# A change to a kernel

A Trainium2 kernel in Tile for eight cores. Each change is traced through the code before it is run; then its result is given, and at the end why.

## The inputs

From the reference program:

~~~python
D_MODEL = 1024
BATCH = 1
SEQ = 1024
DEPTH = 1
CHUNK = 64
EPS = 1e-6
SB_HEADS = 8
SB_HEAD_DIM = 64
SB_WIDTH = SB_HEADS * SB_HEAD_DIM
SB_BLOCK = 128
DN_HEADS = 4
DN_HEAD_DIM = 128
DN_WIDTH = DN_HEADS * DN_HEAD_DIM
CONV_WIDTH = 4
DN_CHUNK = CHUNK
ADA_SCALE = 0.3
IN_SIZES = [SB_WIDTH] * 4 + [DN_WIDTH] * 4 + [DN_HEADS] * 2 + [D_MODEL] * 2
IN_COLS = sum(IN_SIZES)
IN_SPLITS = [int(s) for s in np.cumsum(IN_SIZES)[:-1]]
kernel_name = "hybrid_stickbreak_gated_deltanet_block"
_drawn_inputs = setup_float32
def setup_float32(seed: int = 0) -> dict:
    key = jax.random.key(0)
    ks = jax.random.split(key, 16)
    f32 = jnp.float32
    D = D_MODEL
    nrm = lambda k, shape, s: jax.random.normal(k, shape, f32) * s
    dt = jnp.exp(jax.random.uniform(ks[10], (DEPTH, DN_HEADS), f32, math.log(1e-3), math.log(1e-1)))
    return {
        "x": nrm(ks[0], (BATCH, SEQ, D), 1.0),
        "c": nrm(ks[1], (BATCH, D), 1.0),
        "ada_w": nrm(ks[2], (DEPTH, D, 3 * D), ADA_SCALE * D ** -0.5),
        "ada_b": nrm(ks[3], (DEPTH, 3 * D), 0.02),
        "norm_g": 1.0 + nrm(ks[4], (DEPTH, D), 0.02),
        "w_in": nrm(ks[5], (DEPTH, D, IN_COLS), D ** -0.5),
        "sb_q_g": 1.0 + nrm(ks[6], (DEPTH, SB_HEAD_DIM), 0.02),
        "sb_k_g": 1.0 + nrm(ks[7], (DEPTH, SB_HEAD_DIM), 0.02),
        "conv_w": nrm(ks[8], (DEPTH, CONV_WIDTH, 3 * DN_WIDTH), CONV_WIDTH ** -0.5),
        "dn_a_log": jnp.log(jax.random.uniform(ks[9], (DEPTH, DN_HEADS), f32, 1.0, 16.0)),
        "dn_dt_bias": dt + jnp.log(-jnp.expm1(-dt)),
        "dn_norm_g": 1.0 + nrm(ks[11], (DEPTH, DN_HEAD_DIM), 0.02),
        "w_branch_sb": nrm(ks[12], (DEPTH, SB_WIDTH, D), SB_WIDTH ** -0.5),
        "w_branch_dn": nrm(ks[13], (DEPTH, DN_WIDTH, D), DN_WIDTH ** -0.5),
        "w_out": nrm(ks[14], (DEPTH, D, D), D ** -0.5),
    }
def setup_float32(seed=0):
    import zlib
    import numpy as np
    out = dict(_drawn_inputs(seed))
    spreads = {}
    factors = {'ada_b': 6.337,
     'norm_g': 8.0,
     'sb_q_g': 8.0,
     'sb_k_g': 8.0,
     'dn_a_log': 6.049,
     'dn_dt_bias': 2.745,
     'dn_norm_g': 8.0}
    for name, (base, spread) in spreads.items():
        noise = np.random.default_rng([zlib.crc32(name.encode()), seed]).standard_normal(out[name].shape)
        drawn = base * np.exp(spread * noise) if base else spread * noise
        out[name] = __import__('jax').numpy.asarray(drawn.astype(out[name].dtype))
    for name, factor in factors.items():
        out[name] = (out[name] * factor).astype(out[name].dtype)
    return out
def setup_inputs():
    return {k: jnp.asarray(v).astype(jnp.bfloat16) for k, v in setup_float32(0).items()}
~~~

## The kernel

This version passes the check below. Parts that the changes do not touch are left out, as marked.

~~~python
import numpy as np
import ml_dtypes
import concourse.bass as bass
from concourse import mybir
F32 = mybir.dt.float32
BF = mybir.dt.bfloat16
AF = mybir.ActivationFunctionType
OP = mybir.AluOpType
AX = mybir.AxisListType
GROUPS = [list(range(8))]
P = 128
def input_shard_spec():
    ax = ("core_a", "core_b", "hbm")
    return {"ada_w": (None, None, ax), "ada_b": (None, ax)}
def _consts():
    i = np.arange(P)
    ident = (i[:, None] == i[None, :]).astype(np.float32)
    masks = []
    for l in range(7):
        b = 1 << l
        same = (i[:, None] // (2 * b)) == (i[None, :] // (2 * b))
        low = ((i[:, None] // b) % 2 == 1) & ((i[None, :] // b) % 2 == 0)
# ... lines 23 to 27 left out
    selk = np.zeros((P, 64), np.float32)
    selk[0:64] = 1.0 / 64
    selq = np.zeros((P, 1), np.float32)
# ... lines 31 to 35 left out
def kernel(tc, ins, outs):
# ... lines 37 to 41 left out
    half = pid % 2
# ... lines 43 to 46 left out
    NB = cbf.shape[1]
    with tc.sbuf_pool(name="sb", bufs=1) as sb, tc.sbuf_pool(name="wk", bufs=2) as wk, \
            tc.psum_pool(name="ps", bufs=1) as psp:
        def psA(shape, dt=F32, name="ps"):
            return psp.tile(shape, dt, tag="bankA", bufs=4, name=name)
        def psZ(shape, dt=F32, name="ps"):
            return psp.tile(shape, dt, tag="bankZ", bufs=2, name=name)
        def psW(shape, dt=F32, name="ps"):
            return psp.tile(shape, dt, tag="bankW", bufs=1, name=name)
        def psC(shape, dt=F32, name="ps"):
            return psp.tile(shape, dt, tag="bankC", bufs=1, name=name)
        def T(shape, dt, name, tag=None):
            return sb.tile(shape, dt, name=name, tag=tag or name)
        ACT = mybir.EngineType.Activation
        SP = mybir.EngineType.SP
        PE = mybir.EngineType.PE
        DVE = mybir.EngineType.DVE
        def gather(dst, src, **pat):
            with tc.collective(replica_groups=GROUPS, shared_outs=[dst], sems=1) as cc:
                (recv,) = cc.sems
                inc = cc.remote_dma_broadcast_einops(dst, src, remote_sem=recv, **pat)
                cc.wait_inc(recv, inc, acquire=[dst])
        AGP = dict(repeat="R p f -> S p R f")
# ... lines 70 to 82 left out
        xt = [T([P, 1024], BF, f"xt{i}") for i in range(9)]
# ... lines 84 to 86 left out
        sm = T([15, P], BF, "sm")
# ... lines 88 to 98 left out
        wdn = T([P, 8, 3, P], BF, "wdn")
        cfs = T([P, 3 * P], F32, "cfs")
        wsb = T([P, 8, 4, 64], BF, "wsb")
# ... lines 102 to 118 left out
        ident = cb[:, 0:P]
        onesb = cb[:, P:2 * P]
        trilb = cb[:, 2 * P:3 * P]
        msk = [cb[:, (3 + l) * P:(4 + l) * P] for l in range(7)]
        sbmask = cb[:, 10 * P:10 * P + 1024]
        selk = cb[:, 18 * P:18 * P + 64]
        selq = cb[:, 18 * P + 64:18 * P + 65]
# ... lines 126 to 128 left out
        eps = T([P, 1], F32, "eps")
        nc.vector.memset(eps[:], 1e-6)
        mhalf = T([P, 8], F32, "mhalf")
# ... lines 132 to 137 left out
        ss = T([P, 10], F32, "ss")
        rs = T([P, 10], F32, "rs")
        nc.vector.memset(ss[:], 1.0)
        mod = T([P, 4, 8], F32, "mod")
        hm = T([P, 8, 516], BF, "hm")
        ho = T([P, 8, 512], BF, "ho")
        hw = T([P, 8, P], BF, "hw")
        def sqstat(eng, i):
            junk = wk.tile([P, 1024], BF, name="junk", tag="w", bufs=2)
            if eng == 0:
                nc.scalar.activation(junk[:], xt[i][:], AF.Square, accum_out=ss[:, i:i + 1])
            else:
                nc.vector.tensor_tensor_reduce(out=junk[:], in0=xt[i][:], in1=xt[i][:], scale=1.0, scalar=0.0,
                                               op0=OP.mult, op1=OP.add, accum_out=ss[:, i:i + 1])
        def rstd(lo, hi):
            nc.scalar.activation(rs[:, lo:hi], ss[:, lo:hi], AF.Ln, bias=eps[:], scale=1.0 / 1024)
            nc.scalar.activation(rs[:, lo:hi], rs[:, lo:hi], AF.Exp, scale=-0.5)
        def prange(m, pst, xs, dst, base, dve=1):
            tp = pst([P, 2, 512], BF, name="tp")
            for kk_ in range(2):
                k = 2 * m + kk_
                for q in range(4):
                    nc.tensor.transpose(tp[:, kk_, q * P:(q + 1) * P], xs[q][:, k * P:(k + 1) * P], ident)
            for kk_ in range(2):
                k = 2 * m + kk_
                if kk_ == 0:
                    nc.vector.tensor_scalar(out=dst[:, k, base:base + 512], in0=tp[:, kk_, :], scalar1=mod[:, 1, k:k + 1],
                                            scalar2=mod[:, 0, k:k + 1], op0=OP.mult, op1=OP.add)
                else:
                    nc.scalar.activation(dst[:, k, base:base + 512], tp[:, kk_, :], AF.Identity, scale=mod[:, 1, k:k + 1], bias=mod[:, 0, k:k + 1])
        xo = T([P, 1024], BF, "xo")
        xhh = T([3, 1024], BF, "xhh")
        gqk = T([64, 1], F32, "gqk")
        gb = T([P, 1024], F32, "gb")
        beta = T([P, 4], F32, "beta")
        av = T([P, 4], F32, "av")
        ea = T([P, 1], F32, "ea")
        t0 = T([P, 4], F32, "t0")
        t1 = T([P, 4], F32, "t1")
        t2 = T([P, 4], F32, "t2")
# ... lines 178 to 181 left out
        E = T([P, 4, P], BF, "E")
        Em = T([P, 4, P], BF, "Em")
        eg = T([P, 512], F32, "eg")
        ec = T([P, 3, 4], F32, "ec")
        pT = [T([P, 516], BF, f"pT{s}") for s in range(3)]
        cT = [T([P, 512], BF, f"cT{s}") for s in range(3)]
        qT, kT, vT = cT
# ... lines 189 to 191 left out
        rk = T([P, 4], F32, "rk")
        rq = T([P, 4], F32, "rq")
        rqh = T([P, 4], F32, "rqh")
        bb = T([P, 4], F32, "bb")
        br = T([P, 4], F32, "br")
        be = T([P, 4], F32, "be")
        kS = T([64, 1024], BF, "kS")
        qS = T([64, 1024], BF, "qS")
        zS = T([P, 8, 64], BF, "zS")
        rqs = T([P, 8], F32, "rqs")
        vzf = T([P, 8, P], BF, "vzf")
        def bc(a):
            return a.unsqueeze(2).broadcast_to([P, 4, P])
# ... lines 205 to 210 left out
        ce = T([P, 8], F32, "ce")
        nc.scalar.activation(ce[:], sm1T[:, 8:16], AF.Exp, scale=-1.0)
        nc.vector.tensor_scalar_add(ce[:], ce[:], 1.0)
        nc.vector.reciprocal(ce[:], ce[:])
        scb = T([P, 8], BF, "scb")
        nc.vector.tensor_mul(scb[:], ce[:], sm1T[:, 8:16])
        mp = psA([P, 3])
        for j in range(3):
            for k in range(8):
                nc.tensor.matmul(mp[:, j:j + 1], ada[:, k, j * P:(j + 1) * P], scb[:, k:k + 1], start=(k == 0), stop=(k == 7))
        mloc = T([P, 3], F32, "mloc")
        nc.vector.tensor_tensor(out=mloc[:], in0=mp[:], in1=sm1T[:, 16:19], op=OP.add)
        mall = T([P, 8, 3], F32, "mall")
        gather(mall[:], mloc[:], **AGP)
        mcol = mall[:].rearrange("p r f -> p (r f)")
        nc.vector.tensor_copy(wzb[0:1, 0, 0:1], mloc[0:1, 0:1])
        late_loads()
        warm = psA([P, 384], name="warm")
        for k in range(12):
            nc.tensor.matmul(warm[:], ident, ada[:, k % 8, :], start=True, stop=True)
        sqstat(0, 0)
        sqstat(1, 1)
        sqstat(0, 2)
        sqstat(1, 3)
        rstd(0, 4)
        for i in (0, 1, 3):
            nc.vector.tensor_scalar_mul(xt[i][:], xt[i][:], rs[:, i:i + 1])
        nc.gpsimd.tensor_scalar(out=xt[2][:], in0=xt[2][:], scalar1=rs[:, 2:3], scalar2=0.0, op0=OP.mult, op1=OP.add)
        junkh = wk.tile([3, 1024], BF, name="junkh", tag="w", bufs=2)
        nc.scalar.activation(junkh[:], xh[:], AF.Square, accum_out=ss[0:3, 9:10])
        rstd(9, 10)
        nc.vector.tensor_copy(mod[:, 0, :], mcol[:, 0:8])
        nc.vector.scalar_tensor_tensor(out=mod[:, 1, :], in0=mcol[:, 8:16], scalar=1.0, in1=ng, op0=OP.add, op1=OP.mult)
        for m in range(4):
            prange(m, psA, xt[0:4], hm, 4)
        nc.vector.tensor_scalar_mul(xhh[:], xh[:], rs[0:3, 9:10])
        nc.vector.tensor_scalar_mul(mod[:, 2:4, :], mod[:, 0:2, :], halfm[:])
        zbs = []
        for g in range(2):
            zb = psZ([P, 2, 136], name="zb")
            for c in range(2):
                cc_ = 2 * g + c
                for k in range(8):
                    nc.tensor.matmul(zb[:, c, :], hm[:, k, 4 + P * cc_:4 + P * (cc_ + 1)], wzb[:, k, :], start=(k == 0), stop=(k == 7))
            zbs.append(zb)
        tph = psW([P, 8, 4], BF)
        for k in range(8):
            nc.tensor.transpose(tph[:, k, 0:3], xhh[:, k * P:(k + 1) * P], ident[0:3, 0:3])
        smq = psC([P, 16], BF)
        nc.tensor.transpose(smq[:, 0:15], sm[:], ident[0:15, 0:15])
        smT = T([P, 15], F32, "smT")
        nc.vector.tensor_copy(smT[:], smq[:, 0:15])
        dg = T([P, 12, P], BF, "dg")
        for s in (1, 0, 2):
            for j in range(4):
                n = 3 * j + s
                nc.gpsimd.tensor_scalar(out=dg[:, n, :], in0=ident, scalar1=smT[:, n:n + 1], scalar2=0.0, op0=OP.mult, op1=OP.add)
        for g in range(2):
            nc.vector.tensor_copy(zf[:, 2 * g:2 * g + 2, :], zbs[g][:])
        ba = zf[:, :, 128:136]
        nc.vector.tensor_copy(beta[:], ba[:, :, bass.ds(head, 1)].rearrange("p c o -> p (c o)"))
        nc.vector.tensor_copy(av[:], ba[:, :, bass.ds(head + 4, 1)].rearrange("p c o -> p (c o)"))
        nc.gpsimd.tensor_copy(adf[:], adt[:])
        pps = {}
        def proj(s):
            pp = psA([P, 512])
            for k in range(8):
                nc.tensor.matmul(pp[:], wdn[:, k, s, :], hm[:, k, 4:516], start=(k == 0), stop=(k == 7))
            pps[s] = pp
        def pcopy(s):
            nc.vector.tensor_copy(pT[s][:, 4:516], pps[s][:])
        def conv(s):
            cp = psA([P, 512])
            for j in range(4):
                nc.tensor.matmul(cp[:], dg[:, 3 * j + s, :], pT[s][:, 1 + j:513 + j], start=(j == 0), stop=(j == 3))
            pps[s] = cp
        def act(s):
            sg = wk.tile([P, 512], F32, name="sgc", tag="t512", bufs=3)
            nc.scalar.activation(sg[:], pps[s][:], AF.Tanh, scale=0.5)
            nc.vector.scalar_tensor_tensor(out=cT[s][:], in0=sg[:], scalar=1.0, in1=pps[s][:], op0=OP.add, op1=OP.mult)
        proj(1)
        nc.scalar.activation(beta[:], beta[:], AF.Exp, scale=-1.0)
        nc.scalar.activation(ea[:], adf[:, 0:1], AF.Exp)
        nc.vector.tensor_scalar_add(av[:], av[:], adf[:, 1:2])
        nc.vector.tensor_scalar_mul(t0[:], av[:], -1.0)
        nc.vector.tensor_tensor(out=t0[:], in0=t0[:], in1=av[:], op=OP.min)
        nc.scalar.activation(t1[:], t0[:], AF.Exp)
        for k in range(8):
            nc.vector.tensor_scalar(out=hm[:, k, 1:4], in0=tph[:, k, 0:3], scalar1=mod[:, 3, k:k + 1],
                                    scalar2=mod[:, 2, k:k + 1], op0=OP.mult, op1=OP.add)
        nc.vector.tensor_scalar_add(t2[:], t1[:], 1.0)
        nc.scalar.activation(t3[:], t2[:], AF.Ln)
        nc.scalar.preload_act_table_set("exp_and_others")
        sqstat(0, 4)
        sqstat(0, 5)
        pcopy(1)
        halo = psC([P, 3, 4])
        for s in range(3):
            for k in range(8):
                nc.tensor.matmul(halo[:, s, 0:3], wdn[:, k, s, :], hm[:, k, 1:4], start=(k == 0), stop=(k == 7))
        proj(0)
        nc.vector.tensor_scalar_add(t0[:], t2[:], -1.0)
        nc.vector.tensor_sub(t0[:], t1[:], t0[:])
        nc.vector.reciprocal(t2[:], t2[:])
        nc.vector.tensor_mul(t0[:], t0[:], t2[:])
        for s in (1, 0, 2):
            nc.vector.tensor_copy(pT[s][:, 1:4], halo[:, s, 0:3])
        conv(1)
        nc.vector.tensor_add(t3[:], t3[:], t0[:])
        nc.vector.scalar_tensor_tensor(out=t3[:], in0=av[:], scalar=0.0, in1=t3[:], op0=OP.max, op1=OP.add)
        nc.vector.tensor_scalar(out=ld[:], in0=t3[:], scalar1=ea[:], scalar2=-1.0, op0=OP.mult, op1=OP.mult)
        for c in range(4):
            nc.vector.tensor_scalar_mul(trl[:, c, :], trif, ld[:, c:c + 1])
        trlf = trl[:].rearrange("p c i -> p (c i)")
        pcopy(0)
        proj(2)
        act(1)
        gp_ = psA([P, 4, P], name="gps")
        for c in range(4):
            nc.tensor.matmul(gp_[:, c, :], trl[:, c, :], strf, start=True, stop=True)
        sqk = wk.tile([P, 512], BF, name="sqk", tag="b512", bufs=3)
        nc.vector.tensor_tensor(out=sqk[:], in0=kT[:], in1=kT[:], op=OP.mult)
        nc.scalar.activation(E[:], gp_[:], AF.Exp)
        gcol = psC([P, 3, 4], name="gcol")
        for n, m_ in enumerate((trif, strf, onef)):
            nc.tensor.matmul(gcol[:, n, :], m_, ld[:], start=True, stop=True)
        nc.scalar.activation(ec[:], gcol[:], AF.Exp)
        sqstat(0, 6)
        kqn = psW([P, 2, 4], name="kqn")
        for c in range(4):
            nc.tensor.matmul(kqn[:, 0, c:c + 1], sqk[:, c * P:(c + 1) * P], onesb[:, 0:1], start=True, stop=True)
        conv(0)
        kk = psA([P, 4, P], name="kk")
        for c in range(4):
            nc.tensor.matmul(kk[:, c, :], kT[:, c * P:(c + 1) * P], kT[:, c * P:(c + 1) * P], start=True, stop=True)
        nc.vector.tensor_scalar_add(beta[:], beta[:], 1.0)
        nc.vector.reciprocal(beta[:], beta[:])
        nc.vector.tensor_scalar_add(rk[:], kqn[:, 0, :], 4e-6)
        nc.gpsimd.tensor_tensor(out=rk[:], in0=rk[:], in1=mhalf[:, 0:4], op=OP.pow)
        pcopy(2)
        act(0)
        conv(2)
        nc.vector.scalar_tensor_tensor(out=br[:], in0=beta[:], scalar=0.5, in1=rk[:], op0=OP.mult, op1=OP.mult)
        nc.vector.scalar_tensor_tensor(out=bb[:], in0=br[:], scalar=2.0, in1=rk[:], op0=OP.mult, op1=OP.mult)
        nc.vector.tensor_mul(be[:], ec[:, 0, :], bb[:])
        M = T([P, 4, P], BF, "M")
        for c in range(4):
            nc.vector.scalar_tensor_tensor(out=M[:, c, :], in0=kk[:, c, :], scalar=bb[:, c:c + 1], in1=E[:, c, :], op0=OP.mult, op1=OP.mult)
        nc.gpsimd.tensor_tensor(out=Em[:], in0=E[:], in1=trilb.unsqueeze(1).broadcast_to([P, 4, P]), op=OP.mult)
        B = [T([P, 4, P], BF, f"B{l}") for l in range(7)]
        for l in range(7):
            eng = nc.vector if l < 1 else nc.gpsimd
            eng.tensor_tensor(out=B[l][:], in0=M[:], in1=msk[l].unsqueeze(1).broadcast_to([P, 4, P]), op=OP.mult)
        sqstat(0, 7)
        act(2)
        sgz = wk.tile([P, 4, P], F32, name="sgz", tag="t512", bufs=3)
        nc.scalar.activation(sgz[:], zf[:, :, 0:128], AF.Tanh, scale=0.5)
        sqstat(0, 8)
        nc.scalar.preload_act_table_set("natural_log_exp_and_others")
        def p_xhat():
            nc.vector.tensor_scalar(out=rs[:, 4:9], in0=ss[:, 4:9], scalar1=1.0 / 1024, scalar2=1e-6, op0=OP.mult, op1=OP.add)
            nc.gpsimd.tensor_tensor(out=rs[:, 4:9], in0=rs[:, 4:9], in1=mhalf[:, 0:5], op=OP.pow)
            nc.gpsimd.tensor_scalar(out=xo[:], in0=xt[8][:], scalar1=rs[:, 8:9], scalar2=0.0, op0=OP.mult, op1=OP.add)
            nc.vector.tensor_mul(gqk[:], smT[0:64, 12:13], smT[0:64, 13:14])
        def p_xhat2(i):
            nc.vector.tensor_scalar_mul(xt[i][:], xt[i][:], rs[:, i:i + 1])
        sbs = {}
        def p_qk(src, base, ofs):
            qk = psZ([P, 512], name="qk")
            for k in range(8):
                nc.tensor.matmul(qk[:], wsb[:, k, 0:2, :].rearrange("p a c -> p (a c)"), src[:, k, base:base + 512], start=(k == 0), stop=(k == 7))
            sqs = wk.tile([P, 512], BF, name="sqs", tag="b512", bufs=3)
            nc.scalar.activation(sqs[:], qk[:], AF.Square)
            sbs["qk"], sbs["sqs"] = qk, sqs
        def p_norm(ofs):
            qk, sqs = sbs["qk"], sbs["sqs"]
            kns = psZ([64, 512], name="kns")
            nc.tensor.matmul(kns[:], selk, sqs[:], start=True, stop=True)
            qns = psW([P, 4], name="qns")
            for c in range(4):
                nc.tensor.matmul(qns[:, c:c + 1], sqs[:, c * P:(c + 1) * P], selq, start=True, stop=True)
            rks = wk.tile([64, 512], F32, name="rks", tag="t512", bufs=3)
            rqt = wk.tile([P, 4], F32, name="rqt")
            nc.scalar.copy(qS[:, bass.ds(ofs * 512, 512)], qk[64:128, :])
            nc.scalar.activation(rks[:], kns[:], AF.Ln, bias=eps[0:64])
            nc.scalar.activation(rqt[:], qns[:], AF.Ln, bias=eps[:])
            nc.scalar.activation(rks[:], rks[:], AF.Exp, scale=-0.5)
            nc.scalar.activation(rqt[:], rqt[:], AF.Exp, scale=-0.5)
            nc.vector.tensor_scalar_mul(rqs[:, bass.ds(ofs * 4, 4)], rqt[:], -0.125)
            nc.vector.scalar_tensor_tensor(out=kS[:, bass.ds(ofs * 512, 512)], in0=qk[0:64, :], scalar=gqk[:], in1=rks[:], op0=OP.mult, op1=OP.mult)
        def p_vz(src, base, ofs, c):
            if c == 0:
                sbs["vz"] = psC([P, 4, P], name="vz")
            vz = sbs["vz"]
            for k in range(8):
                nc.tensor.matmul(vz[:, c, :], src[:, k, base + P * c:base + P * (c + 1)], wsb[:, k, 2:4, :].rearrange("p a c -> p (a c)"), start=(k == 0), stop=(k == 7))
            if c == 3:
                nc.scalar.copy(vzf[:, bass.ds(ofs * 4, 4), :], vz[:])
        osb = T([P, 8, 64], BF, "osb")
        sgm = T([P, 16, P], BF, "sgm")
        st = {}
        def p_sig():
            nc.scalar.preload_act_table_set("sigmoid_and_others")
            sgs = wk.tile([P, 8, 64], F32, name="sgs", tag="t512", bufs=3)
            nc.scalar.activation(sgs[:], vzf[:, :, 64:128], AF.Sigmoid)
            nc.gpsimd.tensor_tensor(out=zS[:], in0=vzf[:, :, 64:128], in1=sgs[:], op=OP.mult)
        def p_z(j, a):
            n = P * (j + 1)
            if a == 0:
                st[j] = wk.tile([P, 1032], F32, name="kp", tag="kp", bufs=3)
                nc.gpsimd.memset(st[j][:, n:n + 1], 1.0)
            m = min(512, n - a)
            z = psZ([P, 512], name="z")
            nc.tensor.matmul(z[:, 0:m], qS[:, j * P:(j + 1) * P], kS[:, a:a + m], start=True, stop=True)
            nc.scalar.activation(st[j][:, a:a + m], z[:, 0:m], AF.Sigmoid, scale=rqs[:, j:j + 1])
        def p_scan(j, hi):
            n = P * (j + 1)
            lo = max(0, hi - 256)
            kp = st[j]
            nc.vector.tensor_tensor_scan(out=kp[:, lo:hi][:, ::-1], data0=kp[:, lo:hi][:, ::-1], data1=sbmask[:, 1024 - n + lo:1024 - n + hi][:, ::-1],
                                         initial=kp[:, hi:hi + 1], op0=OP.mult, op1=OP.max)
            if lo == 0:
                w = wk.tile([P, 1024], BF, name="w", tag="w")
                nc.gpsimd.tensor_tensor(out=w[:, 0:n], in0=kp[:, 1:n + 1], in1=kp[:, 0:n], op=OP.subtract)
                st[j, "w"] = w
        def p_wt(j):
            w = st[j, "w"]
            wtp = psW([P, 8, P], BF, name="wtp")
            for b in range(j + 1):
                nc.tensor.transpose(wtp[:, b, :], w[:, b * P:(b + 1) * P], ident)
            wT = wk.tile([P, 8, P], BF, name="wT")
            for a in range(0, j + 1, 4):
                e = min(a + 4, j + 1)
                nc.scalar.copy(wT[:, a:e, :], wtp[:, a:e, :])
            st[j, "wT"] = wT
        def p_ov(j):
            wT = st[j, "wT"]
            ov = psA([P, 64], name="ov")
            for b in range(j + 1):
                nc.tensor.matmul(ov[:], wT[:, b, :], vzf[:, b, 0:64], start=(b == 0), stop=(b == j))
            nc.vector.tensor_mul(osb[:, j, :], ov[:], zS[:, j, :])
        def p_hw(m):
            tp = psW([P, 2, P], BF, name="tpo")
            for q in range(2):
                nc.tensor.transpose(tp[:, q, :], xo[:, (2 * m + q) * P:(2 * m + q + 1) * P], ident)
            for q in range(2):
                k = 2 * m + q
                nc.scalar.activation(hw[:, k, :], tp[:, q, :], AF.Identity, scale=mod[:, 1, k:k + 1], bias=mod[:, 0, k:k + 1])
        def p_mg(g, c):
            if c == 0:
                sbs["mg"] = psC([P, 4, P], name="mg")
            mg = sbs["mg"]
            for k in range(8):
                nc.tensor.matmul(mg[:, c, :], wm[g][:, k, c * P:(c + 1) * P], hw[:, k, :], start=(k == 0), stop=(k == 7))
            if c == 3:
                nc.scalar.activation(sgm[:, 4 * g:4 * g + 4, :], mg[:], AF.Sigmoid)
        mine = (hm, 4, half)
        oth = (ho, 0, 1 - half)
        Q = [lambda: p_qk(*mine), p_xhat, lambda: p_vz(*mine, 0), lambda: p_norm(half)]
        Q += [lambda c=c: p_vz(*mine, c) for c in (1, 2, 3)]
        Q += [lambda i=i: p_xhat2(i) for i in range(4, 8)]
        Q += [lambda m=m: prange(m, psZ, xt[4:8], ho, 0) for m in range(4)]
        Q += [lambda: p_qk(*oth), lambda: p_vz(*oth, 0), lambda: p_norm(1 - half)]
        Q += [lambda c=c: p_vz(*oth, c) for c in (1, 2, 3)]
        Q += [p_sig]
        mgs = [(lambda g=g, c=c: p_mg(g, c)) for g in range(4) for c in range(4)]
        hws = [lambda m=m: p_hw(m) for m in range(4)]
        def fr(j):
            n = P * (j + 1)
            zs_ = [lambda a=a: p_z(j, a) for a in range(0, n, 512)][::-1]
            zs_ = [lambda a=a: p_z(j, a) for a in range(0, n, 512)]
            return zs_ + [lambda h=h: p_scan(j, h) for h in range(n, 0, -256)]
        order = [7, 6, 5, 4, 3, 2, 1, 0]
        sbq = []
        for n_, j in enumerate(order):
            sbq += fr(j)
            if n_ >= 1:
                sbq.append(lambda j=order[n_ - 1]: p_wt(j))
            if n_ >= 2:
                sbq.append(lambda j=order[n_ - 2]: p_ov(j))
        sbq += [lambda: p_wt(order[7]), lambda: p_ov(order[6]), lambda: p_ov(order[7])]
        fill = hws + mgs
        out_q = []
        nf = 0
        for n_, p_ in enumerate(sbq):
            out_q.append(p_)
            while nf < len(fill) and nf * len(sbq) < (n_ + 1) * len(fill):
# ... lines 498 to 500 left out
        Q += out_q
        def pump(n):
            for _ in range(n):
                if Q:
                    Q.pop(0)()
# ... lines 506 to 512 left out
        for g in range(2):
# ... lines 514 to 516 left out
            Um[g] = wk.tile(G2, BF, name="Um", tag=f"Um{g}")
            nc.vector.tensor_tensor(out=Um[g][:], in0=idb, in1=b0p[:], op=OP.subtract)
            Tm[g] = wk.tile(G2, BF, name="Tm", tag=f"Tm{g}")
            nc.vector.tensor_tensor(out=Tm[g][:], in0=idb, in1=B[0][:, 2 * g:2 * g + 2, :], op=OP.subtract)
        pump(1)
        def extra(l):
            if l == 1:
                ktp = psA([P, 4, P], BF, name="ktp")
                vtp = psA([P, 4, P], BF, name="vtp")
                for c in range(4):
                    nc.tensor.transpose(ktp[:, c, :], kT[:, c * P:(c + 1) * P], ident)
                nc.vector.tensor_tensor(out=kv[:, :, 0, :], in0=ktp[:], in1=bc(be[:]), op=OP.mult)
                nc.vector.tensor_tensor(out=Kt[:], in0=ktp[:], in1=bc(ec[:, 1, :]), op=OP.mult)
                for c in range(4):
                    nc.tensor.transpose(vtp[:, c, :], vT[:, c * P:(c + 1) * P], ident)
                nc.vector.tensor_tensor(out=kv[:, :, 1, :], in0=vtp[:], in1=bc(br[:]), op=OP.mult)
            if l == 2:
                kq = psA([P, 4, P], name="kq")
                for c in range(4):
                    nc.tensor.matmul(kq[:, c, :], kT[:, c * P:(c + 1) * P], qT[:, c * P:(c + 1) * P], start=True, stop=True)
                etp = psA([P, 4, P], BF, name="etp")
                for c in range(4):
                    nc.tensor.transpose(etp[:, c, :], Em[:, c, :], ident)
                ETs = wk.tile([P, 512], BF, name="ETs", tag="b512", bufs=3)
                nc.scalar.copy(ETs[:].rearrange("p (c i) -> p c i", i=P), etp[:])
                nc.vector.tensor_tensor(out=inT[:], in0=kq[:], in1=ETs[:].rearrange("p (c i) -> p c i", i=P), op=OP.mult)
            if l == 3:
                egp = psA([P, 512], name="egp")
                nc.tensor.matmul(egp[:], onef, trlf, start=True, stop=True)
                nc.scalar.activation(eg[:], egp[:], AF.Exp)
                nc.gpsimd.tensor_tensor(out=qe[:], in0=qT[:], in1=eg[:], op=OP.mult)
                sqq = wk.tile([P, 512], BF, name="sqq", tag="b512", bufs=3)
                nc.gpsimd.tensor_tensor(out=sqq[:], in0=qT[:], in1=qT[:], op=OP.mult)
                st["sqq"] = sqq
            if l == 5:
                qn_ = psA([P, 4], name="qn_")
                for c in range(4):
                    nc.tensor.matmul(qn_[:, c:c + 1], st["sqq"][:, c * P:(c + 1) * P], onesb[:, 0:1], start=True, stop=True)
                nc.vector.tensor_scalar_add(rq[:], qn_[:], 4e-6)
                nc.gpsimd.tensor_tensor(out=rq[:], in0=rq[:], in1=mhalf[:, 0:4], op=OP.pow)
                nc.vector.tensor_scalar_mul(rq[:], rq[:], float(128 ** -0.5))
                nc.vector.tensor_scalar_mul(rqh[:], rq[:], 0.5)
        Ys = [None, None]
        def inv_y(l, g):
            yp = psA(G2, name="yp")
            for c in range(2):
                nc.tensor.matmul(yp[:, c, :], B[l][:, 2 * g + c, :], Um[g][:, c, :], start=True, stop=True)
            Ys[g] = wk.tile(G2, BF, name="Y", tag=f"Y{g}")
            nc.scalar.mul(Ys[g][:], yp[:], -1.0)
        def inv_u(l, g):
            Y = Ys[g]
            up = psA(G2, name="up")
            for c in range(2):
                nc.tensor.matmul(up[:, c, :], Tm[g][:, c, :], Y[:, c, :], start=True, stop=True)
            Un = wk.tile(G2, BF, name="Um", tag=f"Um{g}")
            nc.vector.tensor_tensor(out=Un[:], in0=Um[g][:], in1=up[:], op=OP.add)
            Um[g] = Un
            if l < 6:
                tp_ = psA(G2, name="tp_")
                Tn = wk.tile(G2, BF, name="Tm", tag=f"Tm{g}")
                if g == 0:
                    for c in range(2):
                        nc.tensor.matmul(tp_[:, c, :], Y[:, c, :], Tm[g][:, c, :], start=True, stop=True)
                    nc.vector.tensor_tensor(out=Tn[:], in0=Tm[g][:], in1=tp_[:], op=OP.add)
                else:
                    for c in range(2):
                        nc.tensor.matmul(tp_[:, c, :], Y[:, c, :], Tm[g][:, c, :], start=True, stop=False)
                        nc.tensor.matmul(tp_[:, c, :], ident, Tm[g][:, c, :], start=False, stop=True)
                    nc.scalar.copy(Tn[:], tp_[:])
                Tm[g] = Tn
        for l in range(1, 7):
            for g in range(2):
                inv_y(l, g)
                if g == 1:
                    extra(l)
                else:
                    pump(2)
            for g in range(2):
                inv_u(l, g)
                pump(1 if g == 0 else 2)
        WU = T([P, 4, 2, P], BF, "WU", tag="xt2")
        Bc = T([P, 4, P], F32, "Bc")
        AT = T([P, 4, P], BF, "AT")
# ... lines 600 to 617 left out
        S = T([P, P], BF, "S1")
# ... lines 619 to 627 left out
        for c in range(1, 4):
            sp = psA([P, P], name="sp")
            nc.tensor.matmul(sp[:], AT[:, c, :], S[:], start=True, stop=True)
            S = T([P, P], BF, f"S{c + 1}")
# ... lines 632 to 646 left out
        D = [T([P, P], BF, f"D{c}") for c in range(4)]
# ... lines 648 to 650 left out
        def outc(c):
            nc.tensor.matmul(op_[:, c, :], inT[:, c, :], WU[:, c, 1, :], start=True, stop=False)
            nc.tensor.matmul(op_[:, c, :], Qh[:, c, :], D[c][:], start=False, stop=True)
            osq = wk.tile([P, P], F32, name="osq")
            nc.scalar.activation(osq[:], op_[:, c, :], AF.Square, accum_out=so[:, c:c + 1])
# ... lines 656 to 725 left out
        for n in range(4):
# ... lines 727 to 730 left out
            tmp = wk.tile([P, 256], F32, name="tmp", tag="t512", bufs=3)
# ... lines 732 to 738 left out
~~~

## The check

Each version is built for the chip and then run in the instruction-level simulator with its race detector on. The run must end, and the outputs must be finite and agree with the reference within bounds. A version can fail by a data race, a semaphore race, a deadlock, NaN or inf, wrong values, a read of memory that it has not written, or a refusal by the build. The simulator fills memory that was never written with NaN and refuses most reads of bytes that still belong to an earlier tile. Tile gives a tile its slot at its first write; tiles of one tag take their slots in the order in which the code first writes them, while other ready work may be reordered; a deadlock over slots is found when the kernel is built.

## Change 1, to the kernel above

~~~diff
--- before.py
+++ after.py
@@ -160,7 +160,7 @@
                     nc.tensor.transpose(tp[:, kk_, q * P:(q + 1) * P], xs[q][:, k * P:(k + 1) * P], ident)
             for kk_ in range(2):
                 k = 2 * m + kk_
-                if kk_ == 0:
+                if kk_ == 0 or m == 3:
                     nc.vector.tensor_scalar(out=dst[:, k, base:base + 512], in0=tp[:, kk_, :], scalar1=mod[:, 1, k:k + 1],
                                             scalar2=mod[:, 0, k:k + 1], op0=OP.mult, op1=OP.add)
                 else:
@@ -214,6 +214,7 @@
         nc.vector.reciprocal(ce[:], ce[:])
         scb = T([P, 8], BF, "scb")
         nc.vector.tensor_mul(scb[:], ce[:], sm1T[:, 8:16])
+        sqstat(1, 1)
         mp = psA([P, 3])
         for j in range(3):
             for k in range(8):
@@ -228,10 +229,18 @@
         warm = psA([P, 384], name="warm")
         for k in range(12):
             nc.tensor.matmul(warm[:], ident, ada[:, k % 8, :], start=True, stop=True)
+        smq = psC([P, 16], BF)
+        nc.tensor.transpose(smq[:, 0:15], sm[:], ident[0:15, 0:15])
+        smT = T([P, 15], F32, "smT")
+        nc.vector.tensor_copy(smT[:], smq[:, 0:15])
+        dg = T([P, 12, P], BF, "dg")
+        for s in (1, 0, 2):
+            for j in range(4):
+                n = 3 * j + s
+                nc.gpsimd.tensor_scalar(out=dg[:, n, :], in0=ident, scalar1=smT[:, n:n + 1], scalar2=0.0, op0=OP.mult, op1=OP.add)
         sqstat(0, 0)
-        sqstat(1, 1)
         sqstat(0, 2)
-        sqstat(1, 3)
+        sqstat(0, 3)
         rstd(0, 4)
         for i in (0, 1, 3):
             nc.vector.tensor_scalar_mul(xt[i][:], xt[i][:], rs[:, i:i + 1])
@@ -245,6 +254,12 @@
             prange(m, psA, xt[0:4], hm, 4)
         nc.vector.tensor_scalar_mul(xhh[:], xh[:], rs[0:3, 9:10])
         nc.vector.tensor_scalar_mul(mod[:, 2:4, :], mod[:, 0:2, :], halfm[:])
+        tph = psW([P, 8, 4], BF)
+        for k in range(8):
+            nc.tensor.transpose(tph[:, k, 0:3], xhh[:, k * P:(k + 1) * P], ident[0:3, 0:3])
+        for k in range(8):
+            nc.vector.tensor_scalar(out=hm[:, k, 1:4], in0=tph[:, k, 0:3], scalar1=mod[:, 3, k:k + 1],
+                                    scalar2=mod[:, 2, k:k + 1], op0=OP.mult, op1=OP.add)
         zbs = []
         for g in range(2):
             zb = psZ([P, 2, 136], name="zb")
@@ -253,18 +268,6 @@
                 for k in range(8):
                     nc.tensor.matmul(zb[:, c, :], hm[:, k, 4 + P * cc_:4 + P * (cc_ + 1)], wzb[:, k, :], start=(k == 0), stop=(k == 7))
             zbs.append(zb)
-        tph = psW([P, 8, 4], BF)
-        for k in range(8):
-            nc.tensor.transpose(tph[:, k, 0:3], xhh[:, k * P:(k + 1) * P], ident[0:3, 0:3])
-        smq = psC([P, 16], BF)
-        nc.tensor.transpose(smq[:, 0:15], sm[:], ident[0:15, 0:15])
-        smT = T([P, 15], F32, "smT")
-        nc.vector.tensor_copy(smT[:], smq[:, 0:15])
-        dg = T([P, 12, P], BF, "dg")
-        for s in (1, 0, 2):
-            for j in range(4):
-                n = 3 * j + s
-                nc.gpsimd.tensor_scalar(out=dg[:, n, :], in0=ident, scalar1=smT[:, n:n + 1], scalar2=0.0, op0=OP.mult, op1=OP.add)
         for g in range(2):
             nc.vector.tensor_copy(zf[:, 2 * g:2 * g + 2, :], zbs[g][:])
         ba = zf[:, :, 128:136]
@@ -288,6 +291,17 @@
             sg = wk.tile([P, 512], F32, name="sgc", tag="t512", bufs=3)
             nc.scalar.activation(sg[:], pps[s][:], AF.Tanh, scale=0.5)
             nc.vector.scalar_tensor_tensor(out=cT[s][:], in0=sg[:], scalar=1.0, in1=pps[s][:], op0=OP.add, op1=OP.mult)
+        def rest_stats(lo, hi):
+            n = hi - lo
+            nc.vector.tensor_scalar(out=rs[:, lo:hi], in0=ss[:, lo:hi], scalar1=1.0 / 1024, scalar2=1e-6, op0=OP.mult, op1=OP.add)
+            nc.gpsimd.tensor_tensor(out=rs[:, lo:hi], in0=rs[:, lo:hi], in1=mhalf[:, 0:n], op=OP.pow)
+        halo = psC([P, 3, 4])
+        def halo_mm(s):
+            for k in range(8):
+                nc.tensor.matmul(halo[:, s, 0:3], wdn[:, k, s, :], hm[:, k, 1:4], start=(k == 0), stop=(k == 7))
+        sqstat(0, 4)
+        sqstat(0, 5)
+        halo_mm(1)
         proj(1)
         nc.scalar.activation(beta[:], beta[:], AF.Exp, scale=-1.0)
         nc.scalar.activation(ea[:], adf[:, 0:1], AF.Exp)
@@ -295,117 +309,135 @@
         nc.vector.tensor_scalar_mul(t0[:], av[:], -1.0)
         nc.vector.tensor_tensor(out=t0[:], in0=t0[:], in1=av[:], op=OP.min)
         nc.scalar.activation(t1[:], t0[:], AF.Exp)
-        for k in range(8):
-            nc.vector.tensor_scalar(out=hm[:, k, 1:4], in0=tph[:, k, 0:3], scalar1=mod[:, 3, k:k + 1],
-                                    scalar2=mod[:, 2, k:k + 1], op0=OP.mult, op1=OP.add)
         nc.vector.tensor_scalar_add(t2[:], t1[:], 1.0)
         nc.scalar.activation(t3[:], t2[:], AF.Ln)
         nc.scalar.preload_act_table_set("exp_and_others")
-        sqstat(0, 4)
-        sqstat(0, 5)
+        nc.vector.tensor_scalar_add(t0[:], t2[:], -1.0)
+        nc.vector.tensor_copy(pT[1][:, 1:4], halo[:, 1, 0:3])
         pcopy(1)
-        halo = psC([P, 3, 4])
-        for s in range(3):
-            for k in range(8):
-                nc.tensor.matmul(halo[:, s, 0:3], wdn[:, k, s, :], hm[:, k, 1:4], start=(k == 0), stop=(k == 7))
+        halo_mm(0)
+        halo_mm(2)
         proj(0)
-        nc.vector.tensor_scalar_add(t0[:], t2[:], -1.0)
+        sqstat(0, 6)
         nc.vector.tensor_sub(t0[:], t1[:], t0[:])
         nc.vector.reciprocal(t2[:], t2[:])
         nc.vector.tensor_mul(t0[:], t0[:], t2[:])
-        for s in (1, 0, 2):
-            nc.vector.tensor_copy(pT[s][:, 1:4], halo[:, s, 0:3])
-        conv(1)
         nc.vector.tensor_add(t3[:], t3[:], t0[:])
         nc.vector.scalar_tensor_tensor(out=t3[:], in0=av[:], scalar=0.0, in1=t3[:], op0=OP.max, op1=OP.add)
         nc.vector.tensor_scalar(out=ld[:], in0=t3[:], scalar1=ea[:], scalar2=-1.0, op0=OP.mult, op1=OP.mult)
         for c in range(4):
             nc.vector.tensor_scalar_mul(trl[:, c, :], trif, ld[:, c:c + 1])
         trlf = trl[:].rearrange("p c i -> p (c i)")
+        conv(1)
+        for s in (0, 2):
+            nc.vector.tensor_copy(pT[s][:, 1:4], halo[:, s, 0:3])
         pcopy(0)
-        proj(2)
-        act(1)
+        nc.vector.tensor_scalar_add(beta[:], beta[:], 1.0)
+        nc.vector.reciprocal(beta[:], beta[:])
         gp_ = psA([P, 4, P], name="gps")
         for c in range(4):
             nc.tensor.matmul(gp_[:, c, :], trl[:, c, :], strf, start=True, stop=True)
+        act(1)
         sqk = wk.tile([P, 512], BF, name="sqk", tag="b512", bufs=3)
         nc.vector.tensor_tensor(out=sqk[:], in0=kT[:], in1=kT[:], op=OP.mult)
         nc.scalar.activation(E[:], gp_[:], AF.Exp)
+        proj(2)
+        kqn = psW([P, 2, 4], name="kqn")
+        for c in range(4):
+            nc.tensor.matmul(kqn[:, 0, c:c + 1], sqk[:, c * P:(c + 1) * P], onesb[:, 0:1], start=True, stop=True)
+        kk = psA([P, 4, P], name="kk")
+        for c in range(4):
+            nc.tensor.matmul(kk[:, c, :], kT[:, c * P:(c + 1) * P], kT[:, c * P:(c + 1) * P], start=True, stop=True)
+        nc.vector.tensor_scalar_add(rk[:], kqn[:, 0, :], 4e-6)
+        nc.gpsimd.tensor_tensor(out=rk[:], in0=rk[:], in1=mhalf[:, 0:4], op=OP.pow)
+        pcopy(2)
+        conv(0)
         gcol = psC([P, 3, 4], name="gcol")
         for n, m_ in enumerate((trif, strf, onef)):
             nc.tensor.matmul(gcol[:, n, :], m_, ld[:], start=True, stop=True)
+        sqstat(0, 7)
+        act(0)
         nc.scalar.activation(ec[:], gcol[:], AF.Exp)
-        sqstat(0, 6)
-        kqn = psW([P, 2, 4], name="kqn")
-        for c in range(4):
-            nc.tensor.matmul(kqn[:, 0, c:c + 1], sqk[:, c * P:(c + 1) * P], onesb[:, 0:1], start=True, stop=True)
-        conv(0)
-        kk = psA([P, 4, P], name="kk")
-        for c in range(4):
-            nc.tensor.matmul(kk[:, c, :], kT[:, c * P:(c + 1) * P], kT[:, c * P:(c + 1) * P], start=True, stop=True)
-        nc.vector.tensor_scalar_add(beta[:], beta[:], 1.0)
-        nc.vector.reciprocal(beta[:], beta[:])
-        nc.vector.tensor_scalar_add(rk[:], kqn[:, 0, :], 4e-6)
-        nc.gpsimd.tensor_tensor(out=rk[:], in0=rk[:], in1=mhalf[:, 0:4], op=OP.pow)
-        pcopy(2)
-        act(0)
-        conv(2)
         nc.vector.scalar_tensor_tensor(out=br[:], in0=beta[:], scalar=0.5, in1=rk[:], op0=OP.mult, op1=OP.mult)
         nc.vector.scalar_tensor_tensor(out=bb[:], in0=br[:], scalar=2.0, in1=rk[:], op0=OP.mult, op1=OP.mult)
-        nc.vector.tensor_mul(be[:], ec[:, 0, :], bb[:])
         M = T([P, 4, P], BF, "M")
         for c in range(4):
             nc.vector.scalar_tensor_tensor(out=M[:, c, :], in0=kk[:, c, :], scalar=bb[:, c:c + 1], in1=E[:, c, :], op0=OP.mult, op1=OP.mult)
-        nc.gpsimd.tensor_tensor(out=Em[:], in0=E[:], in1=trilb.unsqueeze(1).broadcast_to([P, 4, P]), op=OP.mult)
         B = [T([P, 4, P], BF, f"B{l}") for l in range(7)]
         for l in range(7):
             eng = nc.vector if l < 1 else nc.gpsimd
             eng.tensor_tensor(out=B[l][:], in0=M[:], in1=msk[l].unsqueeze(1).broadcast_to([P, 4, P]), op=OP.mult)
-        sqstat(0, 7)
+            if l == 2:
+                rest_stats(4, 8)
+        nc.gpsimd.tensor_tensor(out=Em[:], in0=E[:], in1=trilb.unsqueeze(1).broadcast_to([P, 4, P]), op=OP.mult)
+        conv(2)
+        nc.vector.tensor_mul(be[:], ec[:, 0, :], bb[:])
         act(2)
         sgz = wk.tile([P, 4, P], F32, name="sgz", tag="t512", bufs=3)
         nc.scalar.activation(sgz[:], zf[:, :, 0:128], AF.Tanh, scale=0.5)
-        sqstat(0, 8)
         nc.scalar.preload_act_table_set("natural_log_exp_and_others")
-        def p_xhat():
-            nc.vector.tensor_scalar(out=rs[:, 4:9], in0=ss[:, 4:9], scalar1=1.0 / 1024, scalar2=1e-6, op0=OP.mult, op1=OP.add)
-            nc.gpsimd.tensor_tensor(out=rs[:, 4:9], in0=rs[:, 4:9], in1=mhalf[:, 0:5], op=OP.pow)
+        def p_xhat2(i):
+            nc.vector.tensor_scalar_mul(xt[i][:], xt[i][:], rs[:, i:i + 1])
+        def p_own():
+            sqstat(0, 8)
+            rest_stats(8, 9)
             nc.gpsimd.tensor_scalar(out=xo[:], in0=xt[8][:], scalar1=rs[:, 8:9], scalar2=0.0, op0=OP.mult, op1=OP.add)
             nc.vector.tensor_mul(gqk[:], smT[0:64, 12:13], smT[0:64, 13:14])
-        def p_xhat2(i):
-            nc.vector.tensor_scalar_mul(xt[i][:], xt[i][:], rs[:, i:i + 1])
         sbs = {}
-        def p_qk(src, base, ofs):
-            qk = psZ([P, 512], name="qk")
-            for k in range(8):
-                nc.tensor.matmul(qk[:], wsb[:, k, 0:2, :].rearrange("p a c -> p (a c)"), src[:, k, base:base + 512], start=(k == 0), stop=(k == 7))
-            sqs = wk.tile([P, 512], BF, name="sqs", tag="b512", bufs=3)
-            nc.scalar.activation(sqs[:], qk[:], AF.Square)
-            sbs["qk"], sbs["sqs"] = qk, sqs
-        def p_norm(ofs):
-            qk, sqs = sbs["qk"], sbs["sqs"]
-            kns = psZ([64, 512], name="kns")
-            nc.tensor.matmul(kns[:], selk, sqs[:], start=True, stop=True)
-            qns = psW([P, 4], name="qns")
-            for c in range(4):
-                nc.tensor.matmul(qns[:, c:c + 1], sqs[:, c * P:(c + 1) * P], selq, start=True, stop=True)
-            rks = wk.tile([64, 512], F32, name="rks", tag="t512", bufs=3)
-            rqt = wk.tile([P, 4], F32, name="rqt")
-            nc.scalar.copy(qS[:, bass.ds(ofs * 512, 512)], qk[64:128, :])
-            nc.scalar.activation(rks[:], kns[:], AF.Ln, bias=eps[0:64])
-            nc.scalar.activation(rqt[:], qns[:], AF.Ln, bias=eps[:])
-            nc.scalar.activation(rks[:], rks[:], AF.Exp, scale=-0.5)
-            nc.scalar.activation(rqt[:], rqt[:], AF.Exp, scale=-0.5)
-            nc.vector.tensor_scalar_mul(rqs[:, bass.ds(ofs * 4, 4)], rqt[:], -0.125)
-            nc.vector.scalar_tensor_tensor(out=kS[:, bass.ds(ofs * 512, 512)], in0=qk[0:64, :], scalar=gqk[:], in1=rks[:], op0=OP.mult, op1=OP.mult)
-        def p_vz(src, base, ofs, c):
-            if c == 0:
-                sbs["vz"] = psC([P, 4, P], name="vz")
-            vz = sbs["vz"]
-            for k in range(8):
-                nc.tensor.matmul(vz[:, c, :], src[:, k, base + P * c:base + P * (c + 1)], wsb[:, k, 2:4, :].rearrange("p a c -> p (a c)"), start=(k == 0), stop=(k == 7))
-            if c == 3:
-                nc.scalar.copy(vzf[:, bass.ds(ofs * 4, 4), :], vz[:])
+        def proj_pieces(src, base, ofs):
+            v = {}
+            def qk(k0):
+                if k0 == 0:
+                    v["qk"] = psZ([P, 512], name="qk")
+                for k in range(k0, k0 + 2):
+                    nc.tensor.matmul(v["qk"][:], wsb[:, k, 0:2, :].rearrange("p a c -> p (a c)"), src[:, k, base:base + 512], start=(k == 0), stop=(k == 7))
+            def sq():
+                v["sqs"] = wk.tile([P, 512], BF, name="sqs", tag="b512", bufs=3)
+                nc.scalar.activation(v["sqs"][:], v["qk"][:], AF.Square)
+            def kn():
+                v["kns"] = psZ([64, 512], name="kns")
+                nc.tensor.matmul(v["kns"][:], selk, v["sqs"][:], start=True, stop=True)
+                v["qns"] = psW([P, 4], name="qns")
+                for c in range(4):
+                    nc.tensor.matmul(v["qns"][:, c:c + 1], v["sqs"][:, c * P:(c + 1) * P], selq, start=True, stop=True)
+            def qcopy():
+                nc.scalar.copy(qS[:, bass.ds(ofs * 512, 512)], v["qk"][64:128, :])
+            def lns():
+                v["rks"] = wk.tile([64, 512], F32, name="rks", tag="t512", bufs=3)
+                v["rqt"] = wk.tile([P, 4], F32, name="rqt")
+                nc.scalar.activation(v["rks"][:], v["kns"][:], AF.Ln, bias=eps[0:64])
+                nc.scalar.activation(v["rqt"][:], v["qns"][:], AF.Ln, bias=eps[:])
+            def exps():
+                nc.scalar.activation(v["rks"][:], v["rks"][:], AF.Exp, scale=-0.5)
+                nc.scalar.activation(v["rqt"][:], v["rqt"][:], AF.Exp, scale=-0.5)
+            def kfin():
+                nc.vector.tensor_scalar_mul(rqs[:, bass.ds(ofs * 4, 4)], v["rqt"][:], -0.125)
+                nc.vector.scalar_tensor_tensor(out=kS[:, bass.ds(ofs * 512, 512)], in0=v["qk"][0:64, :], scalar=gqk[:], in1=v["rks"][:], op0=OP.mult, op1=OP.mult)
+            def vz(c):
+                if c == 0:
+                    v["vz"] = psC([P, 4, P], name="vz")
+                for k in range(8):
+                    nc.tensor.matmul(v["vz"][:, c, :], src[:, k, base + P * c:base + P * (c + 1)], wsb[:, k, 2:4, :].rearrange("p a c -> p (a c)"), start=(k == 0), stop=(k == 7))
+            def vcopy():
+                nc.scalar.copy(vzf[:, bass.ds(ofs * 4, 4), :], v["vz"][:])
+            return [lambda: qk(0), lambda: qk(2), lambda: qk(4), lambda: qk(6), lambda: vz(0), sq, lambda: vz(1), kn, qcopy, lambda: vz(2), lns,
+                    lambda: vz(3), exps, vcopy, kfin]
+        def tp_pieces(m):
+            v = {}
+            def tr(q0):
+                if q0 == 0:
+                    v["tp"] = psZ([P, 2, 512], BF, name="tp")
+                k = 2 * m + q0
+                for q in range(4):
+                    nc.tensor.transpose(v["tp"][:, q0, q * P:(q + 1) * P], xt[4 + q][:, k * P:(k + 1) * P], ident)
+            def ev(q0):
+                k = 2 * m + q0
+                if q0 == 0:
+                    nc.vector.tensor_scalar(out=ho[:, k, :], in0=v["tp"][:, q0, :], scalar1=mod[:, 1, k:k + 1],
+                                            scalar2=mod[:, 0, k:k + 1], op0=OP.mult, op1=OP.add)
+                else:
+                    nc.scalar.activation(ho[:, k, :], v["tp"][:, q0, :], AF.Identity, scale=mod[:, 1, k:k + 1], bias=mod[:, 0, k:k + 1])
+            return [lambda: tr(0), lambda: tr(1)], [lambda: ev(0), lambda: ev(1)]
         osb = T([P, 8, 64], BF, "osb")
         sgm = T([P, 16, P], BF, "sgm")
         st = {}
@@ -416,12 +448,16 @@
             nc.gpsimd.tensor_tensor(out=zS[:], in0=vzf[:, :, 64:128], in1=sgs[:], op=OP.mult)
         def p_z(j, a):
             n = P * (j + 1)
+            m = min(512, n - a)
             if a == 0:
                 st[j] = wk.tile([P, 1032], F32, name="kp", tag="kp", bufs=3)
                 nc.gpsimd.memset(st[j][:, n:n + 1], 1.0)
-            m = min(512, n - a)
             z = psZ([P, 512], name="z")
+            st[j, a] = z
             nc.tensor.matmul(z[:, 0:m], qS[:, j * P:(j + 1) * P], kS[:, a:a + m], start=True, stop=True)
+        def p_sg(j, a):
+            m = min(512, P * (j + 1) - a)
+            z = st[j, a]
             nc.scalar.activation(st[j][:, a:a + m], z[:, 0:m], AF.Sigmoid, scale=rqs[:, j:j + 1])
         def p_scan(j, hi):
             n = P * (j + 1)
@@ -438,19 +474,21 @@
             wtp = psW([P, 8, P], BF, name="wtp")
             for b in range(j + 1):
                 nc.tensor.transpose(wtp[:, b, :], w[:, b * P:(b + 1) * P], ident)
-            wT = wk.tile([P, 8, P], BF, name="wT")
-            for a in range(0, j + 1, 4):
-                e = min(a + 4, j + 1)
-                nc.scalar.copy(wT[:, a:e, :], wtp[:, a:e, :])
-            st[j, "wT"] = wT
+            st[j, "wT"] = wk.tile([P, 8, P], BF, name="wT")
+            st[j, "wtp"] = wtp
+        def p_wc(j, a):
+            e = min(a + 4, j + 1)
+            nc.scalar.copy(st[j, "wT"][:, a:e, :], st[j, "wtp"][:, a:e, :])
         def p_ov(j):
             wT = st[j, "wT"]
             ov = psA([P, 64], name="ov")
             for b in range(j + 1):
                 nc.tensor.matmul(ov[:], wT[:, b, :], vzf[:, b, 0:64], start=(b == 0), stop=(b == j))
-            nc.vector.tensor_mul(osb[:, j, :], ov[:], zS[:, j, :])
+            st[j, "ov"] = ov
+        def p_os(j):
+            nc.vector.tensor_mul(osb[:, j, :], st[j, "ov"][:], zS[:, j, :])
         def p_hw(m):
-            tp = psW([P, 2, P], BF, name="tpo")
+            tp = psC([P, 2, P], BF, name="tpo")
             for q in range(2):
                 nc.tensor.transpose(tp[:, q, :], xo[:, (2 * m + q) * P:(2 * m + q + 1) * P], ident)
             for q in range(2):
@@ -464,31 +502,34 @@
                 nc.tensor.matmul(mg[:, c, :], wm[g][:, k, c * P:(c + 1) * P], hw[:, k, :], start=(k == 0), stop=(k == 7))
             if c == 3:
                 nc.scalar.activation(sgm[:, 4 * g:4 * g + 4, :], mg[:], AF.Sigmoid)
-        mine = (hm, 4, half)
-        oth = (ho, 0, 1 - half)
-        Q = [lambda: p_qk(*mine), p_xhat, lambda: p_vz(*mine, 0), lambda: p_norm(half)]
-        Q += [lambda c=c: p_vz(*mine, c) for c in (1, 2, 3)]
-        Q += [lambda i=i: p_xhat2(i) for i in range(4, 8)]
-        Q += [lambda m=m: prange(m, psZ, xt[4:8], ho, 0) for m in range(4)]
-        Q += [lambda: p_qk(*oth), lambda: p_vz(*oth, 0), lambda: p_norm(1 - half)]
-        Q += [lambda c=c: p_vz(*oth, c) for c in (1, 2, 3)]
+        Q = proj_pieces(hm, 4, half)
+        Q[5:5] = [p_own] + [lambda i=i: p_xhat2(i) for i in range(4, 8)]
+        tps = [tp_pieces(m) for m in range(4)]
+        for m in range(4):
+            Q += tps[m][0]
+            Q += tps[m][1]
+        Q += proj_pieces(ho, 0, 1 - half)
         Q += [p_sig]
+        NPROJ = len(Q)
         mgs = [(lambda g=g, c=c: p_mg(g, c)) for g in range(4) for c in range(4)]
         hws = [lambda m=m: p_hw(m) for m in range(4)]
-        def fr(j):
-            n = P * (j + 1)
-            zs_ = [lambda a=a: p_z(j, a) for a in range(0, n, 512)][::-1]
-            zs_ = [lambda a=a: p_z(j, a) for a in range(0, n, 512)]
-            return zs_ + [lambda h=h: p_scan(j, h) for h in range(n, 0, -256)]
         order = [7, 6, 5, 4, 3, 2, 1, 0]
         sbq = []
         for n_, j in enumerate(order):
-            sbq += fr(j)
-            if n_ >= 1:
-                sbq.append(lambda j=order[n_ - 1]: p_wt(j))
+            n = P * (j + 1)
+            sbq += [lambda j=j, a=a: p_z(j, a) for a in range(0, n, 512)]
             if n_ >= 2:
                 sbq.append(lambda j=order[n_ - 2]: p_ov(j))
-        sbq += [lambda: p_wt(order[7]), lambda: p_ov(order[6]), lambda: p_ov(order[7])]
+            sbq += [lambda j=j, a=a: p_sg(j, a) for a in range(0, n, 512)]
+            if n_ >= 1:
+                jj = order[n_ - 1]
+                sbq.append(lambda j=jj: p_wt(j))
+            sbq += [lambda j=j, h=h: p_scan(j, h) for h in range(n, 0, -256)]
+            if n_ >= 1:
+                sbq += [lambda j=jj, a=a: p_wc(j, a) for a in range(0, jj + 1, 4)]
+            if n_ >= 2:
+                sbq.append(lambda j=order[n_ - 2]: p_os(j))
+        sbq += [lambda: p_ov(order[6]), lambda: p_wt(order[7]), lambda: p_os(order[6]), lambda: p_wc(order[7], 0), lambda: p_ov(order[7]), lambda: p_os(order[7])]
         fill = hws + mgs
         out_q = []
         nf = 0
@@ -518,7 +559,6 @@
             nc.vector.tensor_tensor(out=Um[g][:], in0=idb, in1=b0p[:], op=OP.subtract)
             Tm[g] = wk.tile(G2, BF, name="Tm", tag=f"Tm{g}")
             nc.vector.tensor_tensor(out=Tm[g][:], in0=idb, in1=B[0][:, 2 * g:2 * g + 2, :], op=OP.subtract)
-        pump(1)
         def extra(l):
             if l == 1:
                 ktp = psA([P, 4, P], BF, name="ktp")
@@ -589,11 +629,10 @@
                 inv_y(l, g)
                 if g == 1:
                     extra(l)
-                else:
-                    pump(2)
+                pump(2)
             for g in range(2):
                 inv_u(l, g)
-                pump(1 if g == 0 else 2)
+                pump(2)
         WU = T([P, 4, 2, P], BF, "WU", tag="xt2")
         Bc = T([P, 4, P], F32, "Bc")
         AT = T([P, 4, P], BF, "AT")
~~~

### Trace

1. The diff, in order.
 - `prange`: for `m == 3`, odd `k` goes to VectorE.
 - `sqstat(1, 1)` moves above `mp`. It touches `xt1`, `ss[:,1]` and tag `w`.
 - `smq` (bankC), `smT` and `dg` move before the stats. `sqstat(1, 3)` becomes ScalarE.
 - `tph` (bankW) and the `hm[:, k, 1:4]` writes move before `zbs` (bankZ).
 - `rest_stats` and `halo_mm` are new; `halo` is on bankC.
 - The projection, conv and gate stretch is reordered (bankA, C, W).
 - `proj_pieces` and `tp_pieces` replace `p_qk`, `p_norm`, `p_vz` and the second `prange` (bankZ, W, C).
 - `p_z`, `p_wt` and `p_ov` are split into `p_sg`, `p_wc` and `p_os`. `p_hw` moves to bankC.
 - The queue is rebuilt; the pump counts change.

2. `prange`, `m == 3`: the VectorE form uses the same PSUM input and the `[P,1]` scalars `mod[:,1,k]` and `mod[:,0,k]`. It computes the same value as the Identity activation, and VectorE may read PSUM. Closed.

3. Is `xt[1]` loaded before the moved `sqstat(1, 1)`? `nc.vector.memset(ss[:], 1.0)` stands earlier. The loads of `xt` are not printed (the lines after its declaration and `late_loads` are partly left out). The moved call now precedes `late_loads()`, so a load of `xt1` traced inside that helper would be missed. The printed lines neither show nor refute this. It remains a residual risk.

4. `smq` and `dg`: `sm` is read after `late_loads()`, and `ident` is already used by `warm` just above. `smT` is written by `tensor_copy(smT[:], smq[:, 0:15])` before the twelve `dg` writes. bankC's next tile is `halo`, whose first write comes much later. `sqstat(0, 3)` fills `ss[:,3]` before `rstd(0, 4)`. Closed.

5. `tph`: `xhh` and `mod[:, 2:4, :]` are written on the two lines before. The eight `hm[:, k, 1:4]` writes read `tph` and those `mod` columns. bankW is then free for `kqn`. The zb matmuls read `hm` from column 4 on, so they do not need the halo columns. Both `zb` tiles are emptied into `zf` before the next bankZ user.

6. `halo` on one bank: `halo_mm(1)` writes `[:,1,0:3]`, VectorE copies it to `pT[1][:,1:4]`, then `halo_mm(0)` and `halo_mm(2)` write. Could the later start clear finished data? The Trainium skill's PSUM page states that `first_mm` clears bits, not data, over the bank, and each group of eight is complete before the next starts. The copies for `s in (0, 2)` therefore read sums that remain in place. Tile serializes different engines on the bank. `gcol`, the next bankC tile, is written after those copies in code. No cycle: the copies wait on nothing from `gcol`.

7. bankA first writes in this stretch: pp1, pp0, cp1, gps, pp2, kk, cp0, cp2, over four slots.
 - pp2 needs pp1 free: `pcopy(1)` stands earlier.
 - kk needs pp0 free: `pcopy(0)` stands earlier.
 - cp0 needs cp1 free: `act(1)` stands earlier.
 - cp2 needs gps free: the Exp into `E` stands earlier.
 `pps[0]` is overwritten by `conv(0)` after `pcopy(0)`, and `pps[2]` by `conv(2)` after `pcopy(2)`. `conv(0)` reads `pT[0]` columns 1 to 515: 1:4 from halo, 4:516 from `pcopy(0)`. Every column has a writer.

8. Gate values: `t0 = t2 - 1` now comes before the halo copy. `t1` has already taken Exp of the old `t0`, and `t2` is still 1+t1, since its reciprocal comes later and after the Ln into `t3`. `beta` gets +1 and the reciprocal before `br`. `ec` is read by `be` after its Exp. `Em` is written before `extra(2)`. Arithmetic unchanged.

9. `rest_stats(4, 8)` at `l == 2`: `sqstat(0, 4..7)` all precede it; `mhalf[:, 0:4]` lies within 8 columns. `p_own` calls `sqstat(0, 8)` and `rest_stats(8, 9)` before `xo` uses `rs[:, 8:9]`. `p_xhat2` scales `xt4..7` only after their squares were taken. `gqk` is set in `p_own`, before `kfin`.

10. `Q` is 15 pieces with 5 inserted at index 5, so `sq` is at 10, `kn` at 12 and `kfin` at 19. The tp pieces take 20 to 35, the other half 36 to 50, and `p_sig` is 51. bankZ in the first half holds `qk` until `kfin` and `kns` until `lns`: two slots. Each `tp` is emptied by its own `ev` pieces, which follow its `tr` pieces. The second half repeats the first. `vz` holds bankC from `vz(0)` to `vcopy` with no other bankC tile between. `qns` on bankW ends at `lns`. Each call has its own `v`, so the halves do not mix.

11. Tag `b512` has three slots. `ETs` is written at `l == 2` after 10 pumped pieces, so the order is sqk, ETs, sqs, sqq, sqs2. `sqq` takes the slot of `sqk`, long read. sqs2 is piece 41, after `ETs` was read in `extra(2)`. For `t512`, `sgz` plus two `rks` fit three, and `rks` is released in `kfin`. `lns` and `exps` are separate pieces in the right order. No blocked slot.

12. Stick-breaking loop. First trip, j=7: `p_z(7,0)`, `p_z(7,512)` take both Z slots, then both `p_sg`, then scans 1024, 768, 512, 256. Each `kp` piece is sigmoided before its scan, and column `n` is memset in `p_z`. Second trip, j=6: `p_wt(7)`, scans, `p_wc(7,0)`, `p_wc(7,4)`. Third, j=5: `p_ov(7)` reads `wT` filled in the previous trip, and `p_os(7)` follows. Last, j=0: `p_ov(2)`, `p_wt(1)`, `p_wc(1,0)`, `p_os(2)`. The tail then does ov(1), wt(0), os(1), wc(0,0), ov(0), os(0). All eight `osb` rows are written. Lambdas bind `j`, `a`, `h` as defaults; `kp` has at most two live of three, `w` two, `wT` two.

13. `ov` is held from `p_ov` to `p_os` on bankA while inverse or tail tiles pass. Can that deadlock? `p_os` needs only `ov` and `zS`, the latter made by the earlier `p_sig`. It never waits on a later bankA tile, so a tile waiting for that slot is released.

14. `p_hw` on bankC: the four `hws` precede all `mgs` in `fill`, and each empties `tpo` in its own call. `mg` then follows. `vz` is finished before any of them. A left-out bankC tile in the tail would wait for `mg`, which does not depend on it in the printed pieces.

15. Pumps: 8 per `l`, 48 in all, against 52 projection pieces. After the loop `exps`, `vcopy`, `kfin`, `p_sig` and about 100 attention and merge pieces remain. Does the tail drain them? `sbq` is 80 and `fill` 20, so 152 in total with 104 left; the older queue was about 90 with 59 left. The tail's pump counts are left out. A fixed, exact count would leave `osb` unwritten, but `pump` guards with `if Q:`, which is how a generous final drain would be written. This stays open and is not decided by printed lines. `xt4..7` and `ho` have had their last read by piece 47, so tag reuse like `WU` on `xt2` is not endangered there.

16. Weighing: no printed line gives a fault on any schedule. The riskiest new access is bankC's `halo` read between its groups, closed by the complete group before each copy. The unseen points are the load of `xt1` before the moved `sqstat(1, 1)` and the tail's drain of the longer queue. The forecast is a pass.

Verdict before the run: it passes the check (chance of passing: 74 in 100).

### Result

The version passed the check.

## Why change 1 passed

A near version deadlocked:

~~~text
concourse.bass_interp.DeadlockException: Deadlock detected!
Tile wo0_1489 (needed by I-1491, InstDMACopy from kernel.py::728) is waiting for a slot of tag 'wm0' of pool 'sb' (bufs=1); all of that tag's slots are held by wm0_149.
Tile wo1_1490 (needed by I-1492, InstDMACopy from kernel.py::728) is waiting for a slot of tag 'wm1' of pool 'sb' (bufs=1); all of that tag's slots are held by wm1_150.
Tile tpo_1151 (needed by I-1152, InstMatmult from kernel.py::493) is waiting for a slot of tag 'bankW' of pool 'ps' (bufs=1); all of that tag's slots are held by wtp_1141.
[cut]
~~~

From that version to this one:

~~~diff
--- before.py
+++ after.py
@@ -489,5 +489,5 @@
             nc.vector.tensor_mul(osb[:, j, :], st[j, "ov"][:], zS[:, j, :])
         def p_hw(m):
-            tp = psW([P, 2, P], BF, name="tpo")
+            tp = psC([P, 2, P], BF, name="tpo")
             for q in range(2):
                 nc.tensor.transpose(tp[:, q, :], xo[:, (2 * m + q) * P:(2 * m + q + 1) * P], ident)
~~~

The place that could most easily break is `tp = psC([P, 2, P], BF, name="tpo")`. The change splits the transposes of `p_wt` from the copies of `p_wc`, so a `wtp` tile stays live across the pieces queued between them.

Recount with one fill piece appended per pass of the `while` (its body is left out): `sbq` has 80 pieces and `fill` 20, so fills follow `sbq` pieces 0, 4, 8 and 12. Piece 12 is `p_wt(7)`; `p_wc(7, 0)` and `p_wc(7, 4)` are pieces 17 and 18. The fourth fill, `p_hw(3)`, therefore lands between them.

In the near version its `tpo` needs bankW, which has one slot, held by `wtp`. The message says so: `tpo_1151` is "waiting for a slot of tag 'bankW'", "held by wtp_1141". The only differing line moves `tpo` to bankC, free there: `vz` ended in `vcopy`, and all `hws` precede `mgs`.

The message gives the waiting tile and the holder. Why the scheduler could not run the `p_wc` copies first is cut; likely ScalarE's `hw` activations, written earlier and reading `tpo`, stood before them. The waits of `wo0` and `wo1` are likely consequences. The deadlock is found at build, so no program reaches a chip.

The trace in hindsight. The forecast was right; step 14 gives the deciding bank, but never says that `wtp` spans `p_hw(3)`.

Step 13 is false in part: "while inverse or tail tiles pass" fails for the inverse. The printed inverse loop pumps 48 of 52 projection pieces, so no `p_ov` runs there. Its rule, "so a tile waiting for that slot is released", is refuted by the near version: `p_wc` names no `tpo`, yet that build deadlocked. For `ov` itself the conclusion held, since the version passed.

Step 12 omits the fill pieces between `p_wt` and `p_wc`; its counts hold. Recounted and right: 52, 80, 20, 152, 104 left, the older 90 and 59. Step 16 calls the `halo` read the riskiest access; the near version puts the risk at bankW, between `p_wt(7)` and `p_wc(7, 0)`.

Steps 3 and 15 rested on left-out lines. The pass settles both doubts for the simulator: the load of `xt1` and the tail's draining of the queue.

To carry over. When a change splits a PSUM tile's writer and its reader into separate queued pieces, list every piece interleaved between them and check that none first writes a tile of the same single-slot tag.
